# A change to a kernel

A Trainium2 kernel in Tile. Each change is traced through the code before it is run; then its result is given, and at the end why.

## The inputs

From the reference program:

~~~python
D_MODEL = 2048
BATCH = 1
SEQ = 256
DEPTH = 2
CHUNK = 64
Q_BLOCK = 128
D_MIX = D_MODEL
D_ATT = D_MIX // 2
D_SSM = D_MIX - D_ATT
N_HEADS = 8
HEAD_DV = D_ATT // N_HEADS
HEAD_DK = HEAD_DV // 2
SSM_GROUP = 16
N_GROUPS = D_SSM // SSM_GROUP
STATE = 64
N_BUCKETS = 32
MAX_DISTANCE = 128
EPS = 1e-6
NEG_INF = -1e30
D_IN = 4 * D_ATT + 2 * D_SSM
kernel_name = "hybrid_diffattn_s5_parallel_heads"
_drawn_inputs = setup_inputs
def setup_inputs(seed: int = 0) -> dict:
    key = jax.random.key(seed)
    ks = jax.random.split(key, 20)
    f32 = jnp.float32
    nrm = lambda k, shape, s: jax.random.normal(k, shape, f32) * s
    x = jax.random.normal(ks[0], (BATCH, SEQ, D_MODEL), f32)
    rel_bias = nrm(ks[1], (N_BUCKETS, N_HEADS), 0.1)
    pre_norm_g = 1.0 + nrm(ks[2], (DEPTH, D_MODEL), 0.02)
    post_norm_g = 1.0 + nrm(ks[3], (DEPTH, D_MODEL), 0.02)
    w_in = nrm(ks[4], (DEPTH, D_MODEL, D_IN), D_MODEL ** -0.5)
    lambda_q1 = nrm(ks[5], (DEPTH, HEAD_DK), 0.1)
    lambda_k1 = nrm(ks[6], (DEPTH, HEAD_DK), 0.1)
    lambda_q2 = nrm(ks[7], (DEPTH, HEAD_DK), 0.1)
    lambda_k2 = nrm(ks[8], (DEPTH, HEAD_DK), 0.1)
    subln_g = 1.0 + nrm(ks[9], (DEPTH, HEAD_DV), 0.02)
    ssm_a_re = -0.5 + nrm(ks[10], (DEPTH, N_GROUPS, STATE), 0.01)
    ssm_a_im = (math.pi * jnp.arange(STATE, dtype=f32))[None, None, :] + nrm(ks[11], (DEPTH, N_GROUPS, STATE), 0.01)
    ssm_log_dt = jax.random.uniform(ks[12], (DEPTH, N_GROUPS), f32, math.log(1e-3), math.log(1e-1))
    ssm_b_re = nrm(ks[13], (DEPTH, N_GROUPS, STATE, SSM_GROUP), (2 * SSM_GROUP) ** -0.5)
    ssm_b_im = nrm(ks[14], (DEPTH, N_GROUPS, STATE, SSM_GROUP), (2 * SSM_GROUP) ** -0.5)
    ssm_c_re = nrm(ks[15], (DEPTH, N_GROUPS, SSM_GROUP, STATE), (2 * STATE) ** -0.5)
    ssm_c_im = nrm(ks[16], (DEPTH, N_GROUPS, SSM_GROUP, STATE), (2 * STATE) ** -0.5)
    ssm_d = nrm(ks[17], (DEPTH, D_SSM), 1.0)
    w_glu = nrm(ks[18], (DEPTH, D_SSM, 2 * D_SSM), D_SSM ** -0.5)
    w_out = nrm(ks[19], (DEPTH, D_MIX, D_MODEL), D_MIX ** -0.5)
    return {"x": x, "rel_bias": rel_bias, "pre_norm_g": pre_norm_g, "post_norm_g": post_norm_g,
            "w_in": w_in, "lambda_q1": lambda_q1, "lambda_k1": lambda_k1,
            "lambda_q2": lambda_q2, "lambda_k2": lambda_k2, "subln_g": subln_g,
            "ssm_a_re": ssm_a_re, "ssm_a_im": ssm_a_im, "ssm_log_dt": ssm_log_dt,
            "ssm_b_re": ssm_b_re, "ssm_b_im": ssm_b_im, "ssm_c_re": ssm_c_re,
            "ssm_c_im": ssm_c_im, "ssm_d": ssm_d, "w_glu": w_glu, "w_out": w_out}
def setup_inputs(seed=0):
    import zlib
    import numpy as np
    out = dict(_drawn_inputs(seed))
    spreads = {}
    factors = {'subln_g': 2.802,
     'ssm_a_re': 8.0,
     'ssm_b_re': 3.039,
     'ssm_b_im': 3.097,
     'ssm_c_re': 3.063,
     'ssm_c_im': 3.01}
    for name, (base, spread) in spreads.items():
        noise = np.random.default_rng([zlib.crc32(name.encode()), seed]).standard_normal(out[name].shape)
        drawn = base * np.exp(spread * noise) if base else spread * noise
        out[name] = __import__('jax').numpy.asarray(drawn.astype(out[name].dtype))
    for name, factor in factors.items():
        out[name] = (out[name] * factor).astype(out[name].dtype)
    return out
~~~

## The kernel

This version passes the check below.

~~~python
import math
from collections import deque
from contextlib import ExitStack
import concourse.bass as bass
import concourse.tile as tile
from concourse import mybir
from concourse._compat import with_exitstack
from concourse.masks import make_identity
F32 = mybir.dt.float32
F32R = mybir.dt.float32r
I32 = mybir.dt.int32
AF = mybir.ActivationFunctionType
ALU = mybir.AluOpType
AX = mybir.AxisListType
DEPTH = 2
D = 2048
HEADS = 8
NPAIR = 32
EPS = 1e-6
NEG = -1e30
MAGIC = 12582912.0
SC = 70
Y0 = 76
GELU_C = math.sqrt(2.0 / math.pi)
BUCKET_STARTS = [0, 1, 2, 3, 4, 5, 6, 7, 8, 12, 16, 23, 32, 46, 64, 91]
COL = {"q": 0, "k": 1024, "v": 2048, "za": 3072, "u": 4096, "zs": 5120}
@with_exitstack
def hybrid_trunk(ctx: ExitStack, tc, x, rel_bias, pre_norm_g, post_norm_g, w_in, lambda_q1, lambda_k1,
                 lambda_q2, lambda_k2, subln_g, ssm_a_re, ssm_a_im, ssm_log_dt, ssm_b_re, ssm_b_im,
                 ssm_c_re, ssm_c_im, ssm_d, w_glu, w_out, onehot, out):
    nc = tc.nc
    V, A, P, G, SY = nc.vector, nc.scalar, nc.tensor, nc.gpsimd, nc.sync
    cp = ctx.enter_context(tc.tile_pool(name="cp", bufs=1))
    rp = ctx.enter_context(tc.tile_pool(name="rp", bufs=1))
    wp = ctx.enter_context(tc.tile_pool(name="wp", bufs=5))
    sp = ctx.enter_context(tc.tile_pool(name="sp", bufs=3))
    tp = ctx.enter_context(tc.tile_pool(name="tp", bufs=3))
    t5 = ctx.enter_context(tc.tile_pool(name="t5", bufs=2))
    ty = ctx.enter_context(tc.tile_pool(name="ty", bufs=1))
    scp = ctx.enter_context(tc.tile_pool(name="sc", bufs=1))
    st = ctx.enter_context(tc.tile_pool(name="st", bufs=2))
    pa = ctx.enter_context(tc.tile_pool(name="pa", bufs=4, space=bass.MemoryType.PSUM))
    pb = ctx.enter_context(tc.tile_pool(name="pb", bufs=4, space=bass.MemoryType.PSUM))
    dp = ctx.enter_context(tc.tile_pool(name="dp", bufs=1, space=bass.MemoryType.DRAM))
    def R(i, name, dt=F32):
        return rp.tile([128, 2048], dt, tag=f"r{i}", name=name)
    def side(name):
        return pb.tile([128, 512], F32, tag="side", name=name)
    def acc(name):
        return pa.tile([128, 512], F32, tag="acc", name=name)
    def tmp(name):
        return tp.tile([128, 256], F32, tag="tmp", name=name)
    def tmp5(name):
        return t5.tile([128, 512], F32, tag="tmp5", name=name)
    load = [0.0]
    pload = [0.0]
    def tpose(o, i, idn):
        P.transpose(o, i, idn)
        pload[0] += 0.85 * i.shape[0]
    def cost(o):
        n = 1
        for d in o.shape[1:]:
            n *= d
        load[0] += 68 + n / 0.96
        return 68 + n / 0.96
    def mm4(o, l, r, start, stop):
        n, m = r.shape[-1], l.shape[-1]
        pload[0] += max(4 * n, 512) / 2.4 / (128 // max(m, 32)) * (1.0 if m > 64 else 1.7)
        mm(o, l, r, start, stop)
    def mm(o, l, r, start, stop):
        P.matmul(o, lhsT=l, rhs=r, start=start, stop=stop, skip_group_check=True)
    def tt(o, a, b, op):
        V.tensor_tensor(o, a, b, op=op)
        return cost(o)
    def mul(o, a, b):
        return tt(o, a, b, ALU.mult)
    def stt(o, a, s, b, op0, op1):
        V.scalar_tensor_tensor(out=o, in0=a, scalar=s, in1=b, op0=op0, op1=op1)
        return cost(o)
    def ts(o, a, s1, s2, op0, op1=None):
        if op1 is None:
            V.tensor_scalar(o, a, s1, None, op0=op0)
        else:
            V.tensor_scalar(o, a, s1, s2, op0=op0, op1=op1)
        return cost(o)
    def act(o, i, f, **kw):
        A.activation(out=o, in_=i, func=f, **kw)
    ident = cp.tile([128, 128], F32, name="ident")
    ones = cp.tile([128, 128], F32, name="ones")
    eye16 = cp.tile([128, 16], F32, name="eye16")
    bias = cp.tile([128, HEADS, 256], F32, name="bias")
    prm = cp.tile([128, 50], F32, name="prm")
    apow = cp.tile([128, 2, 64, 4], F32, name="apow")
    a4s = cp.tile([128, 2, 64], F32, name="a4s")
    cf = cp.tile([128, 2, 64], F32, name="cf")
    nlam = cp.tile([128, 2], F32, name="nlam")
    rbc = cp.tile([128, 256], F32, name="rbc")
    rst = cp.tile([128, 2, 2], F32, name="rst")
    ssx = cp.tile([128, 2, 4], F32, name="ssx")
    sso = cp.tile([128, 2, 4], F32, name="sso")
    t0t = cp.tile([128, 8, 112], F32, name="t0t")
    t0 = cp.tile([128, 2, 4, 4, 32], F32, name="t0")
    tabs = dp.tile([128, 3072], F32, name="tabs")
    tab = dp.tile([8, 384], F32, name="tab")
    uds = dp.tile([128, 2048], F32, name="uds")
    xsave = dp.tile([256, D], F32, name="xsave")
    pre_g = [prm[:, 16 * l:16 * l + 16] for l in range(2)]
    dsk = [prm[:, 32 + 8 * l:40 + 8 * l] for l in range(2)]
    subg = [prm[:, 48 + l:49 + l] for l in range(2)]
    w_in_v = [w_in[l].rearrange("(k p) c -> p k c", p=128) for l in range(2)]
    w_glu_v = [w_glu[l].rearrange("(k p) c -> p k c", p=128) for l in range(2)]
    w_out_v = [w_out[l].rearrange("(k p) c -> p k c", p=128) for l in range(2)]
    chunks = []
    for l in range(DEPTH):
        chunks += [(l, "U4", n) for n in range(4)] + [(l, "u", b) for b in range(4, 8)]
        for seg in ("q", "k"):
            chunks += [(l, seg, b) for b in range(8)]
        for n in range(2):
            for seg in ("v", "za"):
                chunks += [(l, seg, 4 * n + j) for j in range(4)]
        for seg, n in (("zs", 8), ("glu", 8), ("out", 16)):
            chunks += [(l, seg, b) for b in range(n)]
    NCH = len(chunks)
    LAYER = NCH // DEPTH
    raw = {}
    split = {}
    def emit_dma(hs):
        if hs >= 2 * NCH:
            return
        l, seg, b = chunks[hs // 2]
        h = hs % 2
        t = wp.tile([128, 1024], F32, tag="raw", name="raw")
        raw[hs] = t
        if seg in ("u", "q", "k", "zs"):
            c0 = COL[seg] + 128 * b
            src = w_in_v[l][:, 8 * h:8 * h + 8, c0:c0 + 128]
        elif seg == "glu":
            c0 = 1024 * (1 - h) + 128 * b
            src = w_glu_v[l][:, :, c0:c0 + 128]
        elif seg == "U4":
            src = w_in_v[l][:, 4 * b + 2 * h:4 * b + 2 * h + 2, COL["u"]:COL["u"] + 512]
        elif seg == "out":
            k0, c0 = 4 * (b % 4) + 2 * h, 512 * (b // 4)
            src = w_out_v[l][:, k0:k0 + 2, c0:c0 + 512]
        else:
            k0, c0 = 4 * (b % 4) + 2 * h, COL[seg] + 512 * (b // 4)
            src = w_in_v[l][:, k0:k0 + 2, c0:c0 + 512]
        SY.dma_start(out=t.rearrange("p (k c) -> p k c", k=src.shape[1]), in_=src)
    weave = deque()
    def fill(budget):
        while budget > 0 and weave:
            try:
                budget -= next(weave[0])
            except StopIteration:
                weave.popleft()
    def emit_hi(hs):
        if hs >= 2 * NCH:
            return
        hi = sp.tile([128, 1024], F32R, tag="hi", name="hi")
        act(hi, raw[hs], AF.Copy)
        split[hs] = (hi, None)
    def emit_lo(hs, budget):
        if hs >= 2 * NCH:
            return
        src, hi = raw.pop(hs), split[hs][0]
        lo = sp.tile([128, 1024], F32R, tag="lo", name="lo")
        hf = hi.bitcast(F32)
        if weave and budget > 0:
            fill(budget / 3)
            for p in range(2):
                c = slice(512 * p, 512 * p + 512)
                tt(lo[:, c], src[:, c], hf[:, c], ALU.subtract)
                fill(budget / 3)
        else:
            tt(lo, src, hf, ALU.subtract)
        split[hs] = (hi, lo)
    def newton(o, v, n):
        y = st.tile([128, n], F32, tag=f"nwy{n}", name="nwy")
        h = st.tile([128, n], F32, tag=f"nwh{n}", name="nwh")
        ts(y.bitcast(I32), v.bitcast(I32), 1, None, ALU.logical_shift_right)
        ts(y.bitcast(I32), y.bitcast(I32), -1.0, float(0x5F3759DF), ALU.mult, ALU.add)
        for it in range(3):
            mul(h, y, y)
            mul(h, h, v)
            if it < 2:
                stt(y, h, -3.0, y, ALU.add, ALU.mult)
                ts(v, v, 0.25, None, ALU.mult)
            else:
                stt(o, h, -3.0, y, ALU.add, ALU.mult)
    S = {}
    gens = []
    starts = {}
    def at(hs, g):
        starts.setdefault(hs, []).append(g)
    def advance(todo):
        again = []
        for g in todo:
            try:
                if next(g) == "psum":
                    again.append(g)
            except StopIteration:
                gens.remove(g)
        return again
    def run_first(hs):
        gens.extend(starts.pop(hs, []))
        return advance(list(gens))
    def run_second(todo):
        while todo:
            todo = advance(todo)
    def until(key):
        while key not in S:
            yield
    def load_params():
        pt = R(7, "pt")
        A.dma_start(out=pt[0:32, 0:128], in_=pre_norm_g.rearrange("l (k p) -> (l k) p", p=128))
        A.dma_start(out=pt[32:48, 0:128], in_=ssm_d.rearrange("l (k p) -> (l k) p", p=128))
        A.dma_start(out=pt[48:50, 0:128], in_=subln_g)
        G.dma_start(out=pt[0:64, 128:256], in_=ssm_a_re.rearrange("l (m g) p -> (l m) (g p)", g=2))
        G.dma_start(out=pt[64:128, 128:256], in_=ssm_a_im.rearrange("l (m g) p -> (l m) (g p)", g=2))
        G.dma_start(out=pt[0:64, 256:258], in_=ssm_log_dt.rearrange("l (m g) -> (l m) g", g=2))
        bt = R(8, "bt0")
        G.dma_start(out=bt[0:32, 0:384], in_=onehot)
        G.dma_start(out=bt[0:32, 384:392], in_=rel_bias)
        for i, v in enumerate((lambda_q1, lambda_k1, lambda_q2, lambda_k2)):
            G.dma_start(out=bt[:, 512 + 128 * i:640 + 128 * i].rearrange("p (l d) -> p l d", l=2),
                        in_=v.unsqueeze(0).to_broadcast([128, 2, 64]))
        S["pt"], S["bt0"] = pt, bt
    def params_gen():
        pt, bt = S["pt"], S["bt0"]
        V.tensor_copy(pt[0:64, 384:512].rearrange("p (g q) -> p g q", g=2),
                      pt[0:64, 256:258].unsqueeze(2).to_broadcast([64, 2, 64]))
        V.tensor_reduce(out=eye16, in_=ident.rearrange("p (a c) -> p c a", a=8), axis=AX.X, op=ALU.add)
        yield
        yield "psum"
        ps = side("psp")
        tpose(ps[:, 0:128], pt[:, 128:256], ident)
        tpose(ps[:, 128:192], pt[0:64, 384:512], ident[0:64, 0:64])
        mm4(ps[0:8, 192:512], bt[0:32, 384:392], bt[0:32, 0:320], True, True)
        ps2 = side("psp2")
        mm4(ps2[0:8, 0:64], bt[0:32, 384:392], bt[0:32, 320:384], True, True)
        w = pt[:, 512:].rearrange("p (a c) -> p a c", c=64)
        names = {}
        def T(nm):
            names.setdefault(nm, len(names))
            return w[:, names[nm]]
        act(T("ar"), ps[:, 0:64], AF.Copy)
        act(T("ai"), ps[:, 64:128], AF.Copy)
        act(T("ld"), ps[:, 128:192], AF.Copy)
        act(bt[0:8, 1024:1344], ps[0:8, 192:512], AF.Copy)
        act(bt[0:8, 1344:1408], ps2[0:8, 0:64], AF.Copy)
        weave.append(params_ops(T, bt))
        SY.dma_start(out=tab, in_=bt[0:8, 1024:1408])
        yield
        SY.dma_start(out=tabs, in_=tab.rearrange("h r -> (h r)").unsqueeze(0).to_broadcast([128, 3072]))
        yield
        SY.dma_start(out=bias, in_=bass.AP(tensor=tabs.tensor, offset=tabs.offset + 127,
                                          ap=[[3071, 128], [384, 8], [1, 256]]))
        G.memset(bias[0:64, :, 192:256], NEG)
    def both(*gs):
        gs = list(gs)
        while gs:
            for g in list(gs):
                try:
                    yield next(g)
                except StopIteration:
                    gs.remove(g)
    def params_ops(T, bt):
        def exp_ops(o, xin):
            c, t, n, r, q = T("ec"), T("et"), T("en"), T("er"), T("eq")
            yield ts(c, xin, -87.0, 88.0, ALU.max, ALU.min)
            yield ts(t, c, 1.4426950408889634, MAGIC + 127.0, ALU.mult, ALU.add)
            yield ts(n, t, MAGIC + 127.0, None, ALU.subtract)
            yield stt(r, n, -0.693359375, c, ALU.mult, ALU.add)
            yield stt(r, n, 2.12194440e-4, r, ALU.mult, ALU.add)
            yield ts(q, r, 1.0 / 5040, 1.0 / 720, ALU.mult, ALU.add)
            yield mul(q, q, r)
            for k in (120.0, 24.0, 6.0, 2.0, 1.0):
                yield stt(q, q, 1.0 / k, r, ALU.add, ALU.mult)
            yield ts(t.bitcast(I32), t.bitcast(I32), 23, None, ALU.logical_shift_left)
            yield stt(o, q, 1.0, t, ALU.add, ALU.mult)
        yield from exp_ops(T("dt"), T("ld"))
        yield mul(T("xr"), T("dt"), T("ar"))
        yield mul(T("th"), T("dt"), T("ai"))
        def trig_ops():
            t, n, r, x2, s, c = T("tt"), T("tn"), T("tr"), T("x2"), T("sn"), T("cs")
            yield ts(t, T("th"), 1.0 / (2 * math.pi), MAGIC, ALU.mult, ALU.add)
            yield ts(n, t, MAGIC, None, ALU.subtract)
            yield stt(r, n, -6.28125, T("th"), ALU.mult, ALU.add)
            yield stt(r, n, -1.93500518798828125e-3, r, ALU.mult, ALU.add)
            yield stt(r, n, -3.01991598e-7, r, ALU.mult, ALU.add)
            yield ts(r, r, 0.5, None, ALU.mult)
            yield mul(x2, r, r)
            sc = [1.0 / 6227020800, -1.0 / 39916800, 1.0 / 362880, -1.0 / 5040, 1.0 / 120, -1.0 / 6]
            cc = [1.0 / 479001600, -1.0 / 3628800, 1.0 / 40320, -1.0 / 720, 1.0 / 24, -0.5]
            yield ts(s, x2, sc[0], sc[1], ALU.mult, ALU.add)
            yield ts(c, x2, cc[0], cc[1], ALU.mult, ALU.add)
            yield mul(s, s, x2)
            yield mul(c, c, x2)
            for k in range(2, 6):
                yield stt(s, s, sc[k], x2, ALU.add, ALU.mult)
                yield stt(c, c, cc[k], x2, ALU.add, ALU.mult)
            yield stt(s, s, 1.0, r, ALU.add, ALU.mult)
            yield ts(c, c, 1.0, None, ALU.add)
            yield stt(c, c, 2.0, s, ALU.mult, ALU.mult)
            yield mul(x2, s, s)
            yield ts(x2, x2, -2.0, 1.0, ALU.mult, ALU.add)
        yield from both(exp_ops(T("mag"), T("xr")), trig_ops())
        x2, c = T("x2"), T("cs")
        pr = [apow[:, 0, :, e] for e in range(4)]
        pi = [apow[:, 1, :, e] for e in range(4)]
        yield mul(pr[0], T("mag"), x2)
        yield mul(pi[0], T("mag"), c)
        def cf_ops():
            yield ts(T("nr"), pr[0], 1.0, None, ALU.subtract)
            yield mul(T("den"), T("ar"), T("ar"))
            yield mul(T("d2"), T("ai"), T("ai"))
            yield tt(T("den"), T("den"), T("d2"), ALU.add)
            V.reciprocal(out=T("den"), in_=T("den"))
            yield cost(T("den"))
            for o, p, q, op in ((0, T("nr"), pi[0], ALU.add), (1, pi[0], T("nr"), ALU.subtract)):
                yield mul(T("d2"), p, T("ar"))
                yield mul(T("d3"), q, T("ai"))
                yield tt(T("d2"), T("d2"), T("d3"), op)
                yield mul(cf[:, o], T("d2"), T("den"))
        def pow_ops():
            for e, s, o in ((1, 0, 0), (2, 1, 0), (3, 1, 1)):
                yield mul(T("p2"), pr[s], pr[o])
                yield mul(T("p3"), pi[s], pi[o])
                yield tt(pr[e], T("p2"), T("p3"), ALU.subtract)
                yield mul(T("p2"), pr[s], pi[o])
                yield mul(T("p3"), pi[s], pr[o])
                yield tt(pi[e], T("p2"), T("p3"), ALU.add)
        yield from both(cf_ops(), pow_ops())
        V.tensor_copy(a4s[:, 1], pi[3])
        yield ts(a4s[:, 0], pi[3], -1.0, None, ALU.mult)
        S["pw"] = True
        lm = bt[:, 1536:1792].rearrange("p (a b) -> p a b", a=2)
        for j in range(2):
            yield mul(lm[:, j], bt[:, 512 + 256 * j:640 + 256 * j], bt[:, 640 + 256 * j:768 + 256 * j])
        le = bt[:, 1792:1796]
        V.tensor_reduce(out=le, in_=bt[:, 1536:1792].rearrange("p (a d) -> p a d", d=64), axis=AX.X, op=ALU.add)
        yield 300
        act(le, le, AF.Exp)
        for l in range(2):
            lam_init = 0.8 - 0.6 * math.exp(-0.3 * l)
            yield stt(nlam[:, l:l + 1], le[:, 2 + l:3 + l], -lam_init, le[:, l:l + 1], ALU.add, ALU.subtract)
        S["params"] = True
    def prep_gen(l, slots, w_first):
        K = f"{l}"
        cslot, wslots, gslots = slots
        bt = R(2, "bt")
        cn = R(cslot, "cn")
        cm = R(4, "cm")
        G.memset(cm, 0.0)
        bv = bt[:, 0:1024].rearrange("p (a m c) -> p a m c", a=2, m=NPAIR)
        for a, src in enumerate((ssm_b_re, ssm_b_im)):
            SY.dma_start(out=bv[:, a], in_=src[l].rearrange("(m g) p c -> (g p) m c", g=2))
        cd = cn.rearrange("p (a b d q) -> p a b d q", a=2, b=8, d=2)
        for a, src in enumerate((ssm_c_re, ssm_c_im)):
            for d in range(2):
                SY.dma_start(out=cd[:, a, :, d], in_=src[l].rearrange("(b g) c p -> (g c) b p", g=8))
        for _ in range(4):
            yield
        cv = cn.rearrange("p (a b q) -> p a b q", a=2, b=8)
        cmv = cm.rearrange("p (m a q) -> p m a q", m=NPAIR, a=2)
        ccv = bt[:, 1024:2048].rearrange("p (a m c) -> p a m c", a=2, m=NPAIR)
        for a in range(2):
            for hb in range(2):
                yield "psum"
                ps = side("psc")
                for j in range(4):
                    tpose(ps[:, 128 * j:128 * j + 128], cv[:, a, 4 * hb + j], ident)
                yield
                psv = ps.rearrange("p (m g c) -> p m g c", g=2, c=16)
                for d in range(2):
                    rows = slice(64 * d, 64 * d + 64)
                    act(cmv[rows, 16 * hb:16 * hb + 16, a, 16 * d:16 * d + 16], psv[rows, :, d], AF.Copy,
                        scale=1.0 if a == 0 else -1.0)
                    act(ccv[rows, a, 16 * hb:16 * hb + 16], psv[rows, :, d], AF.Copy)
        yield from until("pw")
        while l and not S["zfree"]:
            yield
        if l == 0:
            zb = rp.tile([128, 4096], F32, tag="big", name="zb")
            zt = [zb[:, 0:2048], zb[:, 2048:4096]]
        else:
            zt = [R(5, "z0"), R(6, "z1")]
        tcn = R(cslot, "ztmp")
        weave.append(z_ops(l, bv, zt, tcn))
        if not w_first:
            weave.append(g_ops(l, ccv, tcn, gslots))
        yield from until("z" + K)
        yield "psum"
        ps = side("pst")
        zv = [z.rearrange("p (a m q) -> p a m q", a=2, m=16) for z in zt]
        for b in range(8):
            for a in range(2):
                for q in range(4):
                    m = 4 * b + q
                    mm4(ps[32 * q:32 * q + 32, 64 * b:64 * b + 64], cmv[:, m, a], zv[m // 16][:, a, m % 16],
                       a == 0, a == 1)
        yield
        act(t0t[:, :, 0:64], ps.rearrange("p (b q) -> p b q", b=8), AF.Copy)
        yield
        dd = tcn[:, 896:1024].rearrange("p (b c) -> p b c", b=8)
        mul(dd, eye16.unsqueeze(1).to_broadcast([128, 8, 16]), dsk[l].unsqueeze(2).to_broadcast([128, 8, 16]))
        tt(t0t[:, :, 48:64], t0t[:, :, 48:64], dd, ALU.add)
        S["cmfree" + K] = True
        if not w_first:
            yield from until("g" + K)
        wi = []
        while l and not S["wfree"]:
            yield
        for b in range(8):
            if b % 4 == 0:
                wi.append(R(wslots[b // 4], "wi"))
            yield "psum"
            ps = side("psw")
            for pp in range(2):
                m = 4 * b + 2 * pp
                for a in range(2):
                    tpose(ps[:, 128 * (2 * pp + a):128 * (2 * pp + a) + 128],
                          zt[m // 16][:, 1024 * a + 64 * (m % 16):1024 * a + 64 * (m % 16) + 128], ident)
            yield
            psv = ps.rearrange("p (h a g q) -> p h a g q", h=2, a=2, g=2)
            wv = wi[b // 4].rearrange("p (b h r a q) -> p b h r a q", b=4, h=2, r=2, a=2)[:, b % 4]
            for r in range(2):
                for g in range(2):
                    act(wv[64 * g:64 * g + 64, :, r], psv[64 * r:64 * r + 64, :, :, g], AF.Copy)
        S["wi" + K] = [w.rearrange("p (b i q) -> p b i q", b=4, i=8) for w in wi]
        if w_first:
            weave.append(g_ops(l, ccv, tcn, gslots))
        yield
    def z_ops(l, bv, zt, tcn):
        cfl = [cf[:, a, 32 * l:32 * l + 32] for a in range(2)]
        apl = [apow[:, a, 32 * l:32 * l + 32, :] for a in range(2)]
        for hf in range(2):
            zv = zt[hf].rearrange("p (a m e c) -> p a m e c", a=2, m=16, e=4)
            zl = zv[:, :, :, 3]
            ms = slice(16 * hf, 16 * hf + 16)
            br, bi = bv[:, 0, ms], bv[:, 1, ms]
            cr = cfl[0][:, ms].unsqueeze(2).to_broadcast([128, 16, 16])
            ci = cfl[1][:, ms].unsqueeze(2).to_broadcast([128, 16, 16])
            t = tcn[:, 0:256].rearrange("p (m c) -> p m c", c=16)
            yield mul(zl[:, 0], br, cr)
            yield mul(t, bi, ci)
            yield tt(zl[:, 0], zl[:, 0], t, ALU.subtract)
            yield mul(zl[:, 1], bi, cr)
            yield mul(t, br, ci)
            yield tt(zl[:, 1], zl[:, 1], t, ALU.add)
            z0 = [zl[:, a].unsqueeze(2).to_broadcast([128, 16, 3, 16]) for a in range(2)]
            ap = [apl[a][:, ms, 0:3][:, :, ::-1].unsqueeze(3).to_broadcast([128, 16, 3, 16]) for a in range(2)]
            t = tcn[:, 0:768].rearrange("p (m e c) -> p m e c", e=3, c=16)
            yield mul(zv[:, 0, :, 0:3], z0[0], ap[0])
            yield mul(t, z0[1], ap[1])
            yield tt(zv[:, 0, :, 0:3], zv[:, 0, :, 0:3], t, ALU.subtract)
            yield mul(zv[:, 1, :, 0:3], z0[1], ap[0])
            yield mul(t, z0[0], ap[1])
            yield tt(zv[:, 1, :, 0:3], zv[:, 1, :, 0:3], t, ALU.add)
        S[f"z{l}"] = True
    def g_ops(l, ccv, tcn, gslots):
        while f"cmfree{l}" not in S:
            yield 100
        apl = [apow[:, a, 32 * l:32 * l + 32, :] for a in range(2)]
        gs = []
        for hf in range(2):
            gc = R(gslots[hf], "gc")
            gv = gc.rearrange("p (m a e c) -> p m a e c", m=16, a=2, e=4)
            ms = slice(16 * hf, 16 * hf + 16)
            cc = [ccv[:, a, ms].unsqueeze(2).to_broadcast([128, 16, 4, 16]) for a in range(2)]
            ap = [apl[a][:, ms].unsqueeze(3).to_broadcast([128, 16, 4, 16]) for a in range(2)]
            tg = tcn[:, 1024:2048].rearrange("p (m e c) -> p m e c", e=4, c=16)
            yield mul(gv[:, :, 0], cc[0], ap[0])
            yield mul(tg, cc[1], ap[1])
            yield tt(gv[:, :, 0], gv[:, :, 0], tg, ALU.subtract)
            yield mul(gv[:, :, 1], cc[0], ap[1])
            yield mul(tg, cc[1], ap[0])
            yield stt(gv[:, :, 1], gv[:, :, 1], -1.0, tg, ALU.mult, ALU.subtract)
            gs.append(gc)
        S[f"gc{l}"] = gs
        S[f"g{l}"] = True
    def build(l, n):
        xt = S["xt"]
        for j in range(2):
            ps = side("psx")
            for i in range(2):
                k = 4 * n + 2 * j + i
                for t in range(2):
                    tpose(ps[:, 256 * i + 128 * t:256 * i + 128 * t + 128],
                                xt[t][:, 128 * k:128 * k + 128], ident)
            for i in range(2):
                k = 4 * n + 2 * j + i
                pv = ps[:, 256 * i:256 * i + 256]
                act(S["hthi"][:, k], pv, AF.Copy, scale=pre_g[l][:, k:k + 1])
                stt(S["htlo"][:, k], pv, pre_g[l][:, k:k + 1], S["hthi"].bitcast(F32)[:, k], ALU.mult, ALU.subtract)
    def rstd_gen(l):
        xt = S["xt"]
        for n in range(4):
            for t in range(2):
                j = tmp5("junk")
                act(j, xt[t][:, 512 * n:512 * n + 512], AF.Square, accum_out=ssx[:, t, n:n + 1])
            yield
        v = st.tile([128, 2], F32, tag="nv", name="nv")
        V.tensor_reduce(out=v, in_=ssx, axis=AX.X, op=ALU.add)
        ts(v, v, 1.0 / D, EPS, ALU.mult, ALU.add)
        newton(rst[:, 0], v, 2)
        ts(rst[:, 1], rst[:, 0], -0.0625, None, ALU.mult)
        ts(rst[:, 0], rst[:, 0], -0.125, None, ALU.mult)
        dg = tmp("dg")
        for t in range(2):
            ts(dg[:, 128 * t:128 * t + 128], ident, rst[:, 0, t:t + 1], None, ALU.mult)
        yield
        yield "psum"
        ps = side("psr")
        mm4(ps[:, 0:256], ones, dg, True, True)
        act(rbc, ps[:, 0:256], AF.Copy)
        yield
    def u_store(b0):
        cut = lambda t: t.rearrange("p (m b c) -> p m (b c)", m=4, b=8)[:, :, 64 * b0:64 * b0 + 256]
        SY.dma_start(out=cut(uds), in_=cut(S["u"]))
    def u_load(b0):
        src = uds.rearrange("(q g n) (m r) -> g m n q r", q=4, g=2, m=4)
        dst = S["U"].rearrange("p (q b) c -> p q (b c)", q=4)
        c = slice(64 * b0, 64 * b0 + 256)
        for g in range(2):
            for m in range(4):
                r = 64 * g + 16 * m
                SY.dma_start(out=dst[r:r + 16, :, c], in_=src[g, m, :, :, c])
    def s_gen(l):
        yield from until(f"wi{l}")
        H = rp.tile([128, 2, NPAIR, 64], F32, tag="big", name="H")
        S["H"] = H
        G.memset(H[:, :, :, 0:1], 0.0)
        U = S["U"]
        for b in range(8):
            while b >= 4 and not S["u2"]:
                yield
            yield "psum"
            ps = side("pss")
            wi = S[f"wi{l}"][b // 4]
            for q in range(4):
                for a in range(2):
                    for g in range(2):
                        rows = slice(64 * g, 64 * g + 64)
                        c = 256 * a + 64 * q
                        mm4(ps[rows, c:c + 64], wi[rows, b % 4, 2 * q + a], U[rows, 8 * q + b], True, True)
            yield
            psv = ps.rearrange("p (a q c) -> p a q c", a=2, q=4)
            act(H[:, :, 4 * b:4 * b + 4, 1:64], psv[:, :, :, 0:63], AF.Copy)
        yield
        weave.append(scan_ops(l))
    def scan_ops(l):
        H = S["H"]
        ar = apow[:, 0, 32 * l:32 * l + 32, 3].unsqueeze(1).to_broadcast([128, 2, 32])
        ai = a4s[:, :, 32 * l:32 * l + 32]
        for s in range(2, 64):
            t1 = scp.tile([128, 2, 32], F32, tag="sc1", name="sc1")
            t2 = scp.tile([128, 2, 32], F32, tag="sc2", name="sc2")
            yield mul(t1, H[:, :, :, s - 1], ar) + SC
            yield mul(t2, H[:, ::-1, :, s - 1], ai)
            yield tt(t1, t1, H[:, :, :, s], ALU.add) + SC
            yield tt(H[:, :, :, s], t1, t2, ALU.add) + SC
        S[f"h{l}"] = True
    def y_gen(l, j):
        assert f"h{l}" in S
        if j == 0:
            S["G"] = R(0, "gm")
            G.memset(S["G"], 0.0)
        H, U, gm = S["H"], S["U"], S["G"]
        for k in range(2):
            b = 2 * j + k
            gc = S[f"gc{l}"][b // 4].rearrange("p (m c) -> p m c", c=16)[:, 32 * (b % 4):32 * (b % 4) + 32]
            gmv = gm[:, 1024 * k:1024 * k + 1024].rearrange("p (m c) -> p m c", c=32)
            for g in range(2):
                rows = slice(64 * g, 64 * g + 64)
                act(gmv[rows, :, 16 * g:16 * g + 16], gc[rows], AF.Copy)
        yield "psum"
        yield "psum"
        pw = []
        for k in range(2):
            pw.append(side("psu"))
            for i in range(4):
                tpose(pw[k][0:64, 128 * i:128 * i + 128], t0t[:, 2 * j + k, 48 - 16 * i:112 - 16 * i], ident)
        yield
        for k in range(2):
            psv = pw[k].rearrange("p (i q g c) -> p i q g c", i=4, g=2, c=16)
            tv = t0[:, k].rearrange("p q i c -> p i q c")
            for g in range(2):
                act(tv[64 * g:64 * g + 64, :, :, 16 * g:16 * g + 16], psv[0:64, :, :, g], AF.Copy)
        yield "psum"
        py = side("psy")
        for q in range(4):
            for a in range(3):
                for k in range(2):
                    b = 2 * j + k
                    po = py[64 * k:64 * k + 64, 128 * q:128 * q + 128]
                    if a < 2:
                        c = 1024 * k + 256 * q + 128 * a
                        mm4(po, H[:, a, 4 * b + q], gm[:, c:c + 128], a == 0, False)
                    else:
                        mm4(po, U[:, 8 * q + b], t0[:, k, q].rearrange("p i c -> p (i c)"), False, True)
        yield
        yt = ty.tile([128, 1024], F32, tag="y", name="y")
        y, sq = yt[:, 0:512], yt[:, 512:1024]
        pv = py.rearrange("p (q i c) -> p i q c", q=4, i=4)
        cut = lambda t: t.rearrange("p (i q c) -> p i q c", q=4, i=4)
        act(cut(y), pv, AF.Copy)
        act(cut(sq), pv, AF.Square, scale=math.sqrt(0.044715))
        stt(sq, sq, 1.0, y, ALU.add, ALU.mult)
        yield
        act(sq, sq, AF.Tanh, scale=GELU_C)
        stt(y, sq, 1.0, y, ALU.add, ALU.mult)
        if j == 0:
            S["ghi"], S["glo"] = R(5, "ghi", F32R), R(6, "glo", F32R)
        yield
        yield "psum"
        pg = side("psg")
        for i in range(4):
            tpose(pg[:, 128 * i:128 * i + 128], y[:, 128 * i:128 * i + 128], ident)
        yield
        hv = S["ghi"].rearrange("p (b c i) -> p i b c", b=8, i=4)[:, :, 2 * j:2 * j + 2]
        lv = S["glo"].rearrange("p (b c i) -> p i b c", b=8, i=4)[:, :, 2 * j:2 * j + 2]
        yv = pg.rearrange("p (i b c) -> p i b c", i=4, b=2)
        act(hv, yv, AF.Copy)
        tt(lv, yv, hv.bitcast(F32), ALU.subtract)
        S[f"y{l}{j}"] = True
    BLK = (slice(256, 384), slice(0, 256))
    def soft_gen(l, h):
        q, k = S["q"], S["k"]
        if h == 0:
            S["att"] = R(2, "att")
            S["as"] = st.tile([128, 2, 16], F32, tag="as", name="as")
        w_ = S["att"][:, 384 * (h % 4):384 * (h % 4) + 384]
        e_ = S["att"][:, 1536:1920]
        s1 = S["as"]
        yield "psum"
        lg = [side("lga"), side("lgb")]
        for o, t in ((0, 1), (256, 0)):
            n = 128 * t + 128
            for m in range(2):
                rows = slice(64 * m, 64 * m + 64)
                mm4(lg[m][:, o:o + n], q[rows, 256 * h + 128 * t:256 * h + 128 * t + 128], k[rows, 256 * h:256 * h + n], True, True)
        yield
        mx = st.tile([128, 4], F32, tag="mx", name="mx")
        sm = st.tile([128, 4], F32, tag="sm", name="sm")
        for m, p in enumerate((w_, e_)):
            for b, bb in enumerate((slice(128, 256), slice(0, 256))):
                V.tensor_tensor_reduce(out=p[:, BLK[b]], in0=lg[m][:, BLK[b]], in1=bias[:, h, bb], op0=ALU.add,
                                       op1=ALU.max, scale=1.0, scalar=-3e38, accum_out=mx[:, 2 * m + b:2 * m + b + 1])
                cost(p[:, BLK[b]])
        ts(mx, mx, -1.0, None, ALU.mult)
        for m, p in enumerate((w_, e_)):
            for b in range(2):
                j = 2 * m + b
                act(p[:, BLK[b]], p[:, BLK[b]], AF.Exp, bias=mx[:, j:j + 1], accum_out=sm[:, j:j + 1])
        yield
        rc = st.tile([128, 4], F32, tag="rc", name="rc")
        V.reciprocal(out=rc, in_=sm)
        V.tensor_copy(s1[:, 0, 2 * h:2 * h + 2], rc[:, 0:2])
        cc = st.tile([128, 2], F32, tag="cc", name="cc")
        stt(cc, sm[:, 0:2], nlam[:, l:l + 1], rc[:, 2:4], ALU.mult, ALU.mult)
        for b in range(2):
            stt(w_[:, BLK[b]], e_[:, BLK[b]], cc[:, b:b + 1], w_[:, BLK[b]], ALU.mult, ALU.add)
    def pv_gen(l, h):
        v, za, s1 = S["v"], S["za"], S["as"]
        w_ = S["att"][:, 384 * (h % 4):384 * (h % 4) + 384]
        yield "psum"
        ps = side("pwt")
        for j in range(3):
            tpose(ps[:, 128 * j:128 * j + 128], w_[:, 128 * j:128 * j + 128], ident)
        yield
        wt = scp.tile([128, 384], F32, tag="wt", name="wt")
        act(wt, ps[:, 0:384], AF.Copy)
        yield "psum"
        po = side("po")
        vv = v.rearrange("p (t c) -> p t c", t=2)[:, :, 128 * h:128 * h + 128]
        mm4(po[:, 0:128], wt[:, 256:384], vv[:, 0], True, True)
        mm4(po[:, 128:256], wt[:, 0:128], vv[:, 0], True, False)
        mm4(po[:, 128:256], wt[:, 128:256], vv[:, 1], False, True)
        yield
        for b in range(2):
            j = tmp("junk")
            act(j[:, 0:128], po[:, 128 * b:128 * b + 128], AF.Square, accum_out=s1[:, 1, 2 * h + b:2 * h + b + 1])
        zv = za.rearrange("p (t c) -> p t c", t=2)[:, :, 128 * h:128 * h + 128]
        mul(zv, zv, po[:, 0:256].rearrange("p (t c) -> p t c", t=2))
        S[f"att{l}{h}"] = True
        if h % 4 == 3:
            w = slice(2 * (h - 3), 2 * (h - 3) + 8)
            a = st.tile([128, 8], F32, tag="a8", name="a8")
            sc = st.tile([128, 8], F32, tag=f"scal{h // 4}", name="scal")
            yield
            mul(a, s1[:, 1, w], s1[:, 0, w])
            stt(a, a, 1.0 / 128, s1[:, 0, w], ALU.mult, ALU.mult)
            ts(a, a, EPS, None, ALU.add)
            newton(sc, a, 8)
            yield
            lam_init = 0.8 - 0.6 * math.exp(-0.3 * l)
            stt(sc, sc, -0.125 * (1.0 - lam_init), s1[:, 0, w], ALU.mult, ALU.mult)
            mul(sc.rearrange("p (h t) -> p h t", t=2), sc.rearrange("p (h t) -> p h t", t=2),
                rst[:, 1].unsqueeze(1).to_broadcast([128, 4, 2]))
            S[f"scal{l}{h // 4}"] = sc
    def attfin_gen(l, h):
        yield from until(f"scal{l}{h // 4}")
        sc = S[f"scal{l}{h // 4}"]
        za = S["za"]
        for t in range(2):
            c = slice(1024 * t + 128 * h, 1024 * t + 128 * h + 128)
            act(za[:, c], za[:, c], AF.Copy, scale=sc[:, 2 * (h % 4) + t:2 * (h % 4) + t + 1])
        yield
        yield "psum"
        ps = side("psf")
        for t in range(2):
            tpose(ps[:, 128 * t:128 * t + 128], za[:, 1024 * t + 128 * h:1024 * t + 128 * h + 128], ident)
        yield
        act(S["mxhi"][:, h], ps[:, 0:256], AF.Copy, scale=subg[l])
        stt(S["mxlo"][:, h], ps[:, 0:256], subg[l], S["mxhi"].bitcast(F32)[:, h], ALU.mult, ALU.subtract)
        yield
    def evac(l, seg, b, ac):
        if seg in ("U4", "u"):
            for j, a in enumerate(ac):
                bb = j if seg == "U4" else b
                o = S["u"].rearrange("p (m b c) -> p b c m", m=4, b=8)[:, bb]
                mul(o, a[:, 0:256].rearrange("p (c m) -> p c m", m=4),
                    rbc.rearrange("p (c m) -> p c m", m=4))
        elif seg in ("q", "k"):
            stt(S[seg][:, 256 * b:256 * b + 256], ac[0][:, 0:256], 0.125 if seg == "q" else 1.0, rbc, ALU.mult, ALU.mult)
        elif seg == "v":
            for t in range(2):
                c0 = 1024 * t + 512 * (b // 4)
                act(S["v"][:, c0:c0 + 512], ac[t], AF.Copy, scale=rst[:, 0, t:t + 1])
        elif seg == "za":
            th = []
            for t in range(2):
                th.append(tmp5("th"))
                act(th[t], ac[t], AF.Tanh, scale=rst[:, 1, t:t + 1])
            yield
            for t in range(2):
                c0 = 1024 * t + 512 * (b // 4)
                stt(S["za"][:, c0:c0 + 512], th[t], 1.0, ac[t], ALU.add, ALU.mult)
        elif seg == "zs":
            z = tmp("z")
            th = tmp("thz")
            mul(z, ac[0][:, 0:256], rbc)
            act(th, z, AF.Tanh, scale=0.5)
            yield
            stt(S["zs"][:, 256 * b:256 * b + 256], th, 1.0, z, ALU.add, ALU.mult)
        elif seg == "glu":
            th = tmp("thg")
            act(th, ac[0][:, 0:256], AF.Tanh, scale=0.25)
            yield
            stt(th, th, 1.0, S["zs"][:, 256 * b:256 * b + 256], ALU.add, ALU.mult)
            stt(th, ac[0][:, 256:512], 0.125, th, ALU.mult, ALU.mult)
            act(S["mxhi"][:, 8 + b], th, AF.Copy)
            yield
            tt(S["mxlo"][:, 8 + b], th, S["mxhi"].bitcast(F32)[:, 8 + b], ALU.subtract)
        elif seg == "out":
            n = b // 4
            for t in range(2):
                j = tmp5("junk")
                act(j, ac[t], AF.Square, accum_out=sso[:, t, n:n + 1])
                stt(S["mg"][:, t, 512 * n:512 * n + 512], ac[t], -0.125, S["pg"][:, 512 * n:512 * n + 512], ALU.mult, ALU.mult)
        yield
    def main(hs):
        i, h = divmod(hs, 2)
        l, seg, b = chunks[i]
        hi, lo = split[hs]
        if seg == "U4":
            if i % LAYER == 0 and h == 0:
                S["acc"] = [acc(f"ac{j}") for j in range(4)]
            hv = hi.rearrange("p (k c) -> p k c", k=2)
            lv = lo.rearrange("p (k c) -> p k c", k=2)
            def one(kk, j):
                k = 4 * b + 2 * h + kk
                o = S["acc"][j][:, 0:256]
                c = slice(128 * j, 128 * j + 128)
                mm(o, hv[:, kk, c], S["hthi"][:, k], k == 0, False)
                mm(o, hv[:, kk, c], S["htlo"][:, k], False, False)
                mm(o, lv[:, kk, c], S["hthi"][:, k], False, k == 15)
            if b == 3 and h == 1:
                for j in range(4):
                    for kk in range(2):
                        one(kk, j)
            else:
                for kk in range(2):
                    for j in range(4):
                        one(kk, j)
            done = b == 3 and h == 1
        elif seg in ("u", "q", "k", "zs"):
            if h == 0:
                S["acc"] = [acc("ac")]
            o = S["acc"][0][:, 0:256]
            hv = hi.rearrange("p (k c) -> p k c", k=8)
            lv = lo.rearrange("p (k c) -> p k c", k=8)
            for kk in range(8):
                k = 8 * h + kk
                mm(o, hv[:, kk], S["hthi"][:, k], k == 0, False)
                mm(o, hv[:, kk], S["htlo"][:, k], False, False)
                mm(o, lv[:, kk], S["hthi"][:, k], False, k == 15)
            done = h == 1
        elif seg == "glu":
            if h == 0:
                S["acc"] = [acc("acg")]
            o = S["acc"][0][:, 256 * h:256 * h + 256]
            hv = hi.rearrange("p (k c) -> p k c", k=8)
            lv = lo.rearrange("p (k c) -> p k c", k=8)
            gh = S["ghi"].rearrange("p (b c) -> p b c", b=8)
            gl = S["glo"].rearrange("p (b c) -> p b c", b=8)
            for k in range(8):
                mm(o, hv[:, k], gh[:, k], k == 0, False)
                mm(o, hv[:, k], gl[:, k], False, False)
                mm(o, lv[:, k], gh[:, k], False, k == 7)
            done = h == 1
        else:
            if b % 4 == 0 and h == 0:
                S["acc"] = [acc("ac0"), acc("ac1")]
            hv = hi.rearrange("p (k c) -> p k c", k=2)
            lv = lo.rearrange("p (k c) -> p k c", k=2)
            ah, al = (S["mxhi"], S["mxlo"]) if seg == "out" else (S["hthi"], S["htlo"])
            for kk in range(2):
                k = 4 * (b % 4) + 2 * h + kk
                for t in range(2):
                    o = S["acc"][t]
                    c = slice(128 * t, 128 * t + 128)
                    mm(o, ah[:, k, c], hv[:, kk], k == 0, False)
                    mm(o, ah[:, k, c], lv[:, kk], False, False)
                    mm(o, al[:, k, c], hv[:, kk], False, k == 15)
            done = b % 4 == 3 and h == 1
        if done:
            S["done"] = evac(l, seg, b, S["acc"])
    def finish_layer(l, n):
        xt, mg = S["xt"], S["mg"]
        if n == 0:
            v = st.tile([128, 2], F32, tag="nv", name="nv")
            S["rs2"] = st.tile([128, 2], F32, tag="rs2", name="rs2")
            V.tensor_reduce(out=v, in_=sso, axis=AX.X, op=ALU.add)
            ts(v, v, 1.0 / D, EPS, ALU.mult, ALU.add)
            newton(S["rs2"], v, 2)
        c = slice(512 * n, 512 * n + 512)
        for t in range(2):
            stt(xt[t][:, c], mg[:, t, c], S["rs2"][:, t:t + 1], xt[t][:, c], ALU.mult, ALU.add)
            dst = out[0] if l == DEPTH - 1 else xsave
            SY.dma_start(out=dst[128 * t:128 * t + 128, c], in_=xt[t][:, c])
    def hooks(l, s):
        if s == 1 + l:
            at(cur[0], rstd_gen(l))
        if s == 8:
            S["u"] = R(0, "u")
        if s == 17:
            S["q"] = R(5, "q")
            S["k"] = R(6, "k")
        if s == 48:
            S["v"] = R(7, "v")
            S["za"] = R(1, "za")
        if s == 81:
            S["zs"] = R((3, 8)[l], "zs")
        if s == 96:
            S["mxhi"] = rp.tile([128, 16, 256], F32R, tag="hthi", name="mxhi")
            S["mxlo"] = rp.tile([128, 16, 256], F32R, tag="htlo", name="mxlo")
        if s == 104:
            S["pg"] = R(7, "pg")
            SY.dma_start(out=S["pg"], in_=post_norm_g[l].unsqueeze(0).to_broadcast([128, D]))
        if s == 112:
            S["mg"] = rp.tile([128, 2, D], F32, tag="big", name="mg")
        if s == 96 and l + 1 < DEPTH:
            at(cur[0], prep_gen(l + 1, (8, (8, 2), (4, 3)), False))
        if s == 124:
            S["xt"] = [R(0, "xt0"), R(1, "xt1")]
            for t in range(2):
                src = x[0] if l == 0 else xsave
                SY.dma_start(out=S["xt"][t], in_=src[128 * t:128 * t + 128])
        if s in (9, 17):
            u_store(0 if s == 9 else 4)
        if s in (10, 18):
            u_load(0 if s == 10 else 4)
        if s == 15:
            at(cur[0], s_gen(l))
        S["u2"] = s >= 20
        S["zfree"] = s >= 113
        S["wfree"] = l > 0
        for h in range(8):
            if s == (52 + 2 * h if h < 4 else 65 + 2 * (h - 4)):
                at(cur[0], soft_gen(l, h))
            if s == (63 + h if h < 4 else 79 + h - 4):
                at(cur[0], pv_gen(l, h))
        for j in range(4):
            if s == Y0 + 4 * j:
                at(cur[0], y_gen(l, j))
        for h in range(8):
            if s == 96 + h:
                at(cur[0], attfin_gen(l, h))
    def warm(n):
        w = acc("warm")
        for _ in range(n):
            mm(w[:, 0:128], ones, ones, True, True)
    cur = [0]
    BUD = 2500.0
    with tc.manual_schedule():
        V.memset(ones, 1.0)
        make_identity(nc, ident)
        S["xt"] = [R(0, "xt0"), R(1, "xt1")]
        def load_x(n):
            for t in range(2):
                SY.dma_start(out=S["xt"][t][:, 512 * n:512 * n + 512], in_=x[0, 128 * t:128 * t + 128, 512 * n:512 * n + 512])
        load_params()
        load_x(0)
        emit_dma(0)
        emit_dma(1)
        load_x(1)
        emit_dma(2)
        emit_dma(3)
        load_x(2)
        emit_dma(4)
        load_x(3)
        G.memset(t0t, 0.0)
        G.memset(t0, 0.0)
        S["U"] = cp.tile([128, NPAIR, 64], F32, name="U")
        warm(8)
        ps = side("psg")
        P.transpose(ps[:, 0:50], S["pt"][0:50, 0:128], ident[0:50, 0:50])
        act(prm, ps[:, 0:50], AF.Copy)
        at(0, params_gen())
        at(2, prep_gen(0, (3, (1, 7), (4, 8)), True))
        S["done"] = None
        bal = 0.0
        for hs in range(2 * NCH):
            cur[0] = hs
            i, h = divmod(hs, 2)
            l, s = divmod(hs, 2 * LAYER)
            load[0] = pload[0] = 0.0
            if s == 0:
                if S["done"] is not None:
                    for _ in S["done"]:
                        pass
                    S["done"] = None
                S["hthi"] = rp.tile([128, 16, 256], F32R, tag="hthi", name="hthi")
                S["htlo"] = rp.tile([128, 16, 256], F32R, tag="htlo", name="htlo")
                if l:
                    warm(8)
                    emit_hi(hs + 2)
                    finish_layer(l - 1, 0)
                build(l, 0)
                if l:
                    finish_layer(l - 1, 1)
                if hs == 0:
                    for j in range(2):
                        emit_hi(j)
                        emit_lo(j, 0)
                    emit_dma(5)
            emit_dma(hs + 6)
            if S["done"] is not None:
                gens.insert(0, S["done"])
                S["done"] = None
            hooks(l, s)
            if hs + 2 not in split:
                emit_hi(hs + 2)
            if l and s in (1, 3):
                finish_layer(l - 1, (s + 3) // 2)
            todo = run_first(hs)
            bal = min(bal, 1500.0) + BUD + pload[0] - load[0] - 1130
            load[0] = 0.0
            emit_lo(hs + 2, 0 if s >= 140 or s < 5 else bal)
            bal -= max(0.0, load[0] - 1130)
            main(hs)
            pload[0] = 0.0
            run_second(todo)
            bal += pload[0]
            if s in (0, 2, 4):
                build(l, s // 2 + 1)
        for _ in S["done"]:
            pass
        for n in range(4):
            finish_layer(DEPTH - 1, n)
        assert not gens and not weave and not starts, (gens, weave, starts)
_INS = ["x", "rel_bias", "pre_norm_g", "post_norm_g", "w_in", "lambda_q1", "lambda_k1", "lambda_q2", "lambda_k2",
        "subln_g", "ssm_a_re", "ssm_a_im", "ssm_log_dt", "ssm_b_re", "ssm_b_im", "ssm_c_re", "ssm_c_im", "ssm_d",
        "w_glu", "w_out"]
_OUTS = [((1, 256, 2048), "float32")]
def _onehot(np):
    o = np.zeros((32, 384), np.float32)
    for r in range(383):
        rel = r - 255
        n = abs(rel)
        b = max(i for i, s in enumerate(BUCKET_STARTS) if s <= n)
        o[b + (16 if rel > 0 else 0), r] = 1.0
    return o
def kernel(**inputs):
    import numpy as _np
    import concourse.bacc as _bacc
    import concourse.tile as _tile
    from concourse import mybir as _mybir
    from concourse.bass_utils import run_bass_kernel_spmd as _run
    nc = _bacc.Bacc("TRN2", target_bir_lowering=False, num_devices=1)
    arrays, args = {}, []
    for name in _INS:
        a = _np.ascontiguousarray(inputs[name])
        arrays[f"in_{name}_dram"] = a
        args.append(nc.dram_tensor(f"in_{name}_dram", a.shape, _mybir.dt.from_np(a.dtype), kind="ExternalInput").ap())
    a = _onehot(_np)
    arrays["in_onehot_dram"] = a
    args.append(nc.dram_tensor("in_onehot_dram", a.shape, _mybir.dt.from_np(a.dtype), kind="ExternalInput").ap())
    for i, (shape, dtype) in enumerate(_OUTS):
        dt = _mybir.dt.from_np(_np.dtype(dtype))
        args.append(nc.dram_tensor(f"out_{i}_dram", shape, dt, kind="ExternalOutput").ap())
    with _tile.TileContext(nc) as tc:
        hybrid_trunk(tc, *args)
    r = _run(nc, [arrays], core_ids=[0])
    return r.results[0]["out_0_dram"]
~~~

## The check

Each version is built for the chip and then run in the instruction-level simulator with its race detector on. The run must end, and the outputs must be finite and agree with the reference within bounds. A version can fail by a data race, a semaphore race, a deadlock, NaN or inf, wrong values, a read of memory that it has not written, or a refusal by the build. The simulator fills memory that was never written with NaN and refuses most reads of bytes that still belong to an earlier tile. Tile gives a tile its slot at its first write; tiles of one tag take their slots in the order in which the code first writes them, while other ready work may be reordered; a deadlock over slots is found when the kernel is built.

## Change 1, to the kernel above

~~~diff
--- before.py
+++ after.py
@@ -20,7 +20,8 @@
 NEG = -1e30
 MAGIC = 12582912.0
 SC = 70
-Y0 = 76
+Y0 = 80
+YS = 3
 GELU_C = math.sqrt(2.0 / math.pi)
 BUCKET_STARTS = [0, 1, 2, 3, 4, 5, 6, 7, 8, 12, 16, 23, 32, 46, 64, 91]
 COL = {"q": 0, "k": 1024, "v": 2048, "za": 3072, "u": 4096, "zs": 5120}
@@ -883,7 +884,7 @@
             if s == (63 + h if h < 4 else 79 + h - 4):
                 at(cur[0], pv_gen(l, h))
         for j in range(4):
-            if s == Y0 + 4 * j:
+            if s == Y0 + YS * j:
                 at(cur[0], y_gen(l, j))
         for h in range(8):
             if s == 96 + h:
@@ -893,7 +894,7 @@
         for _ in range(n):
             mm(w[:, 0:128], ones, ones, True, True)
     cur = [0]
-    BUD = 2500.0
+    BUD = 2400.0
     with tc.manual_schedule():
         V.memset(ones, 1.0)
         make_identity(nc, ident)
~~~

### Trace

1. Hunks.
 - `Y0` goes from 76 to 80 and `YS = 3` is new. Both are Python integers.
 - `s == Y0 + YS * j` moves the `y_gen` starts from 76, 80, 84, 88 to 80, 83, 86, 89. This touches tags r0 (`gm`), r5/r6 (`ghi`, `glo`), `t0`, `y` and the PSUM tag `side`.
 - `BUD` goes from 2500.0 to 2400.0, so less woven Vector work is issued per half-chunk: `params_ops`, `z_ops`, `g_ops`, `scan_ops`.

2. Stages of one `y_gen` started at s0.
 - s0: write `gm`; after two "psum" yields, two `psu` tiles.
 - s0+1: fill `t0`; `psy` matmuls.
 - s0+2: write `yt`.
 - s0+3: Tanh and, for j=0, create `ghi`/`glo`.
 - s0+4: `psg` transposes.
 - s0+5: write `hv`, `lv`.

3. Do stages collide at spacing 3? `gm` for j=1 is written at 83, and j=0 read it at 81. `t0` is rewritten at 84 after the same read. `yt` has `bufs=1`: j=0 is last read by the transposes in the second pass of 82+2=84, and j=1 writes first at 85. The middle pair j=1, 2 gives 87 and 88. Each reuse is traced after the old reader, so Tile's dependencies order it.

4. Is `ghi` complete in time? A layer has 72 chunks, 144 half-chunks; zs covers 80..95 and glu starts at 96. j=3 starts at 89 and ends at 94, so all columns of `ghi`/`glo` are written before `main(96)` reads them. Old readers of r5/r6, `soft_gen` h=7, issued their matmuls at 71.

5. PSUM `side`, four banks. At s=80: `po` of h=4, `pwt` of h=5, two `psu`, four in total. At 81 three, at 83 three, at 84 `psg` plus `psy`. The earlier timing put `psg` on top at 80, making five. Evacuations on ScalarE and VectorE need no later matmul, so no cycle forms.

6. Later owners. `H` (tag big) is last read by `psy` at 90 and `mg` comes at 112. `gc` in r4/r8 is last read at 89, and `prep_gen(1)` rewrites them from 96. `zs` in layer 0 takes r3, whose `tcn` use ended with `g_ops`, ahead of the scan in the deque.

7. Does `assert f"h{l}" in S` hold at 80 with the smaller budget? Per step, 2400 − 1130 − 72 leaves about 1198 ns, against 1298. Layer 0 first needs params (about 93 ops, 12.4 us) and z (14.4 us). Adding the rstd and u/q evacuations and subtracting the 1.5 us carry and 1.7 us of transposes gives about 29.9 us. From s=5 that takes about 25 steps, so z finishes near 29, against 27 before. The three fills' overshoot helps slightly.

8. From z, `t0t` and eight `wi` blocks take 10 steps after detection, `s_gen` nine more, so the scan enters near 49 (47 before). `g_ops` (13.6 us) fits in the `s_gen` window, whose matmuls refill the carry.

9. The scan charges 4 × 135 × 62 = 33.4 us to `load`; `SC` lowers only the fill budget. Through s=79 there are 31 steps: 37.1 + 1.5 + about 14.1 from attention matmuls − 18.2 of Vector work = 34.5 us. The old setting gives 29 × 1.298 in place of 37.1, about 35.1 us. The margin is roughly 1 us, thin but positive; a start at 50 would nearly consume it.

10. Layer 1: the scan can enter near 25 to 30, leaving about 50 steps, so its assertion is comfortable. z1 and g1 start after `zfree` at 113, and `until("wi1")` absorbs slippage. `z_ops` of layer 1 writes r5/r6 after glu's last read at 111.

11. Does a slower `g_ops` of layer 0 still read `bt` (r2) when `att` takes r2? `g_ops` ends near 46, and `att` is first written at 53. `wi` in r1/r7 is consumed by about 48; `za` and `v` are first written later, at 56 or after. `v` in r7 is evacuated from 56.

12. Weighing: no memory or slot fault was found, and no operand changed. The riskiest item is the layer 0 scan deadline, closed narrowly by the count against `assert f"h{l}" in S`. The riskiest access is the reuse of `yt`, closed by `tpose(pg...)` at s0+4 preceding the next write at s0+5. The forecast is a pass, with a build-time assertion as the remaining risk.

Verdict before the run: it passes the check (chance of passing: 82 in 100).

### Result

The version passed the check.

## Why change 1 passed

A near version read memory that it had not written, or went out of bounds:

~~~text
RuntimeError: Attempt to read data for sbuf tensor ghi_3786 (id: 506) accessed memory that's potentially conflicting with
  - q_1007 (line 46, id: 108)
~~~

From that version to this one:

~~~diff
--- before.py
+++ after.py
@@ -22,4 +22,5 @@
 SC = 70
 Y0 = 80
+YS = 3
 GELU_C = math.sqrt(2.0 / math.pi)
 BUCKET_STARTS = [0, 1, 2, 3, 4, 5, 6, 7, 8, 12, 16, 23, 32, 46, 64, 91]
@@ -884,5 +885,5 @@
                 at(cur[0], pv_gen(l, h))
         for j in range(4):
-            if s == Y0 + 4 * j:
+            if s == Y0 + YS * j:
                 at(cur[0], y_gen(l, j))
         for h in range(8):
~~~

The deciding new timing is `ghi`/`glo` against the first `glu` matmul. A layer has 72 chunks, and `glu` begins at chunk 48, so at s = 96. There `main` reads all eight blocks through `gh[:, k]`. A `y_gen` started at s0 writes its columns with `act(hv, yv, AF.Copy)` in the first pass of s0 + 5.

With `YS = 3` the last start is 80 + 9 = 89, so the last columns are written at 94, two half-chunks before the read. The line that keeps this right is `if s == Y0 + YS * j:`.

The near version has `Y0 + 4 * j`. Its last start is 92 and its write falls at 97, after `main(96)` has been traced. Nothing then makes the matmul wait for those columns, and their bytes in r5 still belong to `q`. The message names exactly this pair, `ghi` and `q`. The rule comes from the check: most reads of bytes still held by an earlier tile are refused, this matmul's among them.

The other limit is `assert f"h{l}" in S` at s = 80 with `BUD = 2400.0`. It holds in the built program. Closer spacing also stays legal for the single `y` buffer: the old transposes are at s0 + 4 and the next write is at s0 + 5.

On a chip. No chip run of this version is shown, and a pass in the simulator leaves that open.

The trace in hindsight. The forecast was right. Step 4 decided it: starting at 89, j=3 ends at 94, before `main(96)`. The near version's message supports that deadline. Step 12 ranked the scan deadline and the reuse of `yt` as riskiest; the near run shows that the `ghi` deadline is the one that four-step spacing breaks. The result settles the doubt of steps 7 to 9: the layer 0 scan is fully emitted before s = 80 at the smaller budget. Their entry near 49 and margin of roughly 1 us are estimates that no run measured. The PSUM count in step 5 recounts correctly, with four `side` tiles at s = 80.

To carry over. When a staged generator's start or spacing is moved in a hand-ordered schedule, add its stage count to the last start and compare that write with the first consumer's step. Check separately that whatever the first start asserts has already been emitted.
